# A change to a kernel

A Trainium2 kernel in raw Bass. Each change is traced through the code before it is run; then its result is given, and at the end why.

## The inputs

From the reference program:

~~~python
D_MODEL = 1024
BATCH = 1
SEQ = 256
DEPTH = 1
DEC_BATCH = 8
DEC_SEQ = 1
PAST_LEN = 2048
PAGE_SIZE = 128
N_BRANCH = 4
BR_WIDTH = D_MODEL // 2
N_GROUPS = 4
GROUP_CH = BR_WIDTH // N_GROUPS
CHUNK = 128
CONV_B_WIDTH = 3
POOL_WINDOWS = (2, 4, 8, 16)
POOL_STATE = max(POOL_WINDOWS) - 1
CONF_WIDTH = 31
N_EXPERTS = 64
TOP_K = 8
N_EXPERT_GROUPS = 8
TOPK_GROUPS = 4
D_EXPERT = D_MODEL // 4
D_SHARED = D_EXPERT
ROUTED_SCALE = 2.5
EPS = 1e-6
A_COLS = 2 * BR_WIDTH
B_COLS = 3 * BR_WIDTH
C_COLS = BR_WIDTH
D_COLS = 2 * BR_WIDTH
G_COLS = N_BRANCH * D_MODEL
IN_COLS = A_COLS + B_COLS + C_COLS + D_COLS + G_COLS
IN_SPLITS = (A_COLS, A_COLS + B_COLS, A_COLS + B_COLS + C_COLS, A_COLS + B_COLS + C_COLS + D_COLS)
kernel_name = "hybrid_gated_conv_pool_chunkmlp_moe_decoder_step"
~~~

The reference program's inputs, by name, type and shape:

~~~text
x_prompt: float32 [1, 256, 1024]
x_sample: float32 [8, 1, 1024]
state_conv: float32 [1, 8, 2, 512]
state_pool: float32 [1, 8, 15, 512]
state_conf: float32 [1, 8, 30, 512]
c_prompt: float32 [1, 1024]
c_sample: float32 [8, 1024]
ada_w: float32 [1, 1024, 6144]
ada_b: float32 [1, 6144]
norm1_g: float32 [1, 1024]
norm2_g: float32 [1, 1024]
w_in: float32 [1, 1024, 8192]
sgu_ln_g: float32 [1, 512]
sgu_ln_b: float32 [1, 512]
sgu_w: float32 [1, 4, 128, 128]
sgu_b: float32 [1, 4, 128]
conv_w: float32 [1, 3, 512]
pool_w: float32 [1, 4, 128, 128]
pool_scale: float32 [1, 512]
conf_w: float32 [1, 31, 512]
conf_b: float32 [1, 512]
conf_ln_g: float32 [1, 512]
conf_ln_b: float32 [1, 512]
w_branch: float32 [1, 4, 512, 1024]
w_out: float32 [1, 1024, 1024]
router_w: float32 [1, 1024, 64]
router_bias: float32 [1, 64]
e_gate: float32 [1, 64, 1024, 256]
e_up: float32 [1, 64, 1024, 256]
e_down: float32 [1, 64, 256, 1024]
s_gate: float32 [1, 1024, 256]
s_up: float32 [1, 1024, 256]
s_down: float32 [1, 256, 1024]
final_g: float32 [1024]
~~~

## The kernel

This version passes the check below. Parts that the changes do not touch are left out, as marked.

~~~python
from contextlib import ExitStack
import numpy as np
import concourse.bass as bass
from concourse import mybir
F32 = mybir.dt.float32
F32R = mybir.dt.float32r
I32 = mybir.dt.int32
BF16 = mybir.dt.bfloat16
ALU = mybir.AluOpType
ACT = mybir.ActivationFunctionType
AX = mybir.AxisListType
P = 128
D = 1024
KT = D // P
BR = D // 2
CT = BR // P
SEQ = 256
NS = 8
TOK = SEQ + NS
TILES = [(0, P), (P, P), (2 * P, NS)]
NC_ROWS = NS + 1
# ... lines 22 to 25 left out
FE = D // 4
EPS = 1e-6
ROUTED_SCALE = 2.5
BLK = 512
UNIT = BLK // 2
ADA_TILE = 32
ADA_COLS = BLK // 4
# ... lines 33 to 42 left out
FIRST_BRANCH = SPLIT_AT["win", 8 + 2 * BR_ORDER[0], 0]
PER_BRANCH = 6
# ... lines 45 to 50 left out
def jobs_of_mixer():
# ... lines 52 to 54 left out
    for kind, j in BLOCKS:
# ... lines 56 to 68 left out
        elif kind == "win":
# ... lines 70 to 77 left out
        elif kind == "br":
# ... lines 79 to 108 left out
ROUNDS = -(-TOK // CAP)
UNROLL = 4
NPARAM = 8
HALF = CAP // 2
# ... lines 113 to 118 stand in the diff
def bass_decoder_step(nc, x_prompt, x_sample, state_conv, state_pool, state_conf, c_prompt, c_sample,
                      ada_w, ada_b, norm1_g, norm2_g, w_in, sgu_ln_g, sgu_ln_b, sgu_w, sgu_b,
                      conv_w, pool_w, pool_scale, conf_w, conf_b, conf_ln_g, conf_ln_b,
                      w_branch, w_out, router_w, router_bias, e_gate, e_up, e_down,
# ... lines 123 to 125 left out
    with ExitStack() as ctx:
        def sb(name, shape, dt=F32):
            return ctx.enter_context(nc.sbuf_tensor(name, shape, dt))
        twins = {}
        def sb_twin(name, shape):
            t = sb(name, shape)
            at = nc.sbuf_base - 4 * int(np.prod(shape[1:]))
            twins[name] = nc.alloc_sbuf_tensor_at(name + "_r", shape, F32R, offset=at)
            return t
        def as_r(ap):
            return bass.AP(tensor=twins[ap.tensor.name], offset=ap.offset, ap=ap.ap)
        def sem(name):
            return ctx.enter_context(nc.semaphore(name))
        psum = ctx.enter_context(nc.psum_tensor("psum", [P, NBANK, 512], F32))
        wexp = sb_twin("wexp", [P, UNROLL, SLOTF])
# ... lines 141 to 144 left out
        def take(n):
            at = used[0]
            used[0] += n
            assert used[0] <= 2 * SLOTF
            return early[:, at:at + n]
# ... lines 150 to 158 left out
        convH = take(CT * NS * HC).rearrange("p (c s h) -> p c s h", c=CT, h=HC)
        poolH = take(CT * NS * HP).rearrange("p (c s h) -> p c s h", c=CT, h=HP)
        confH = take(CT * NS * HF).rearrange("p (c s h) -> p c s h", c=CT, h=HF)
# ... lines 162 to 168 stand in the diff
        AT_V = CT * TOK
        AT_LN, AT_SGU = AT_V + 3 * BR, AT_V + 5 * BR
        dcv = mid[:, 0:CT * TOK].rearrange("p (c t) -> p c t", c=CT)
        v_sb = mid[:, AT_V:AT_LN].rearrange("p (t c) -> p t c", t=3)
        lnv = mid[:, AT_LN:AT_SGU].rearrange("p (a c) -> p a c", a=2)
        sgub, poolw, wsT = [mid[:, AT_SGU + n * BR:AT_SGU + (n + 1) * BR].rearrange("p (g q) -> p g q", g=CT) for n in range(3)]
        crow = mid[0:NC_ROWS, 0:D]
# ... lines 176 to 181 stand in the diff
        rtb = sb("rtb", [P, NE])
        cT = sb("cT", [P, KT, NC_ROWS])
        prm = sb("prm", [P, CT, NPROW])
        S1 = sb("S1", [P, KT, NC_ROWS])
        G1 = sb("G1", [P, KT, NC_ROWS])
# ... lines 187 to 192 left out
        sel8 = sb("sel8", [NC_ROWS, P])
# ... lines 194 to 232 left out
        y_rows = mT[:, :, :].rearrange("p k t -> p (k t)")[:, 0:2 * D].rearrange("p (b d) -> p b d", b=2)
        xg = [xn[:, 0, :], xn[:, 1, :], xn[:, 2, :], bc[:, 2, :]]
        used[0] = 0
# ... lines 236 to 242 stand in the diff
        posm_job = in_mid(3 * NE).rearrange("p (t e) -> p t e", t=3)
        tab_job = in_mid(3 * NE * LISTC // 2).bitcast(BF16).rearrange("p (t e c) -> p t e c", t=3, c=LISTC)
        oh_job = in_mid(3 * P).bitcast(BF16).rearrange("p (b t c) -> p b t c", b=2, t=3)
# ... lines 246 to 256 left out
        squares = early[:, AT_CGP:AT_CGP + D]
# ... lines 258 to 264 left out
        sh_part = mTf[:, 1056:1056 + D].rearrange("p (h n) -> p h n", h=2)
# ... lines 266 to 271 left out
        names = """cnt_ready ld_c ya_ready v_stored sh_load ld_mod2 consts tables_zero x2_sq
                   sh_down_load h2_stored up_done down_done shared_done x_xt x_w even_load moe_done
                   fin_ready out_done pool_chain ld_stage wg_masked states_done w_hi w_lo h2_ready
                   lst_ready xt_done dma_may_go scatter_row_ready ys_act ys_dve x2_ready
                   ld_fin x_idx x_gat x_y x_sc even_taken fin_samples st_stored c_silu
                   x_norm h_split v_ready ws_ready ld_param pooled_ready g2_rows dconv_ready sq_ready
                   y_split m_split sel_ready oh_ready list_done shared_taken act_ready
# ... lines 279 to 285 stand in the diff
        scattered = [sem(f"scattered{b}") for b in range(2)]
        gu_full = [sem(f"gu_full{s}") for s in range(UNROLL)]
        down_full = [sem(f"down_full{s}") for s in range(UNROLL)]
        def col(c, r, n=P):
# ... lines 290 to 294 left out
        def free(ins, name):
            return ins.then_inc(bank_free[bank_of(name)[0]], 1)
# ... lines 297 to 299 left out
        def rows_of(i, t, n, a, b):
            return mod[0:n, i * D + a:i * D + b] if t == 2 else bc[0:n, i, a:b]
        def need(eng, sem_, value):
            if not isinstance(value, int) or value > 0:
                eng.wait_ge(sem_, value)
        def unit_source(kind, j, h):
# ... lines 306 to 308 left out
            at = j * BLK + h * UNIT
            return w[0, :, at:at + UNIT].rearrange("(k p) n -> p k n", p=P)
# ... lines 311 to 314 left out
        def low(u, q):
            view = unit_view(u)
            n = view.shape[2] // 2
            return view[:, :, q * n:(q + 1) * n]
# ... lines 319 to 327 left out
            eng.wait_ge(ring_full[i % RING], 16 * (i // RING + 1))
        w_gu = [wexp[:, s, 0:4096].rearrange("p (a k f) -> p k a f", a=2, k=KT) for s in range(UNROLL)]
        w_dn = [wexp[:, s, 4096:6144].rearrange("p (j n) -> p j n", j=2) for s in range(UNROLL)]
        def is_large(i, j):
# ... lines 332 to 337 stand in the diff
        fin_y = wexp[:, 1, :].rearrange("p (a t d) -> p a t d", a=2, t=3)
        def extra_passes(eng, step):
            eng.wait_ge(S["cnt_ready"], 1)
            longest = eng.value_load(cnt_i[0:1, 0:1], min_val=0, max_val=TOK)
# ... lines 342 to 347 left out
        def _(sp):
            sp.dma_start(crow[0:NS], c_sample).then_inc(S["ld_c"], 16)
            sp.dma_start(crow[NS:NC_ROWS], c_prompt).then_inc(S["ld_c"], 16)
# ... lines 351 to 355 left out
            def load_parameters():
                await_full(sp, ("modT", 3))
                load(mod[:, :], ada_b[0:1, 2 * D:].to_broadcast([NC_ROWS, 4 * D]), "ld_mod2")
# ... lines 359 to 371 left out
                load(bc[0:NC_ROWS, 2, :], norm2_g.to_broadcast([NC_ROWS, D]), "ld_param")
            for j in range(4):
                load_ada(j)
            for i, u in enumerate(SPLIT):
# ... lines 376 to 382 left out
                n, at = divmod(i - FIRST_BRANCH, PER_BRANCH)
                if i >= FIRST_BRANCH:
                    if (n, at) == (0, 3):
# ... lines 386 to 389 left out
                    if 0 < n < 4 and at == 2:
                        await_full(sp, ("ada", 3 + 2 * n))
                        load_ada(4 + 2 * n)
                    if n < 4 and at == 5:
# ... lines 394 to 406 left out
            def rows_of_expert(view, e):
                return view[e] if isinstance(e, int) else view[bass.ds(e, 1)].rearrange("e p n -> (e p) n")
            def expert_of(i, j):
                if isinstance(i, int) and i == 0:
                    return j
                at = UNROLL * i + j
                entry = order_i[0:1, at:at + 1] if isinstance(i, int) else order_i[0:1, bass.ds(at, 1)]
                return sp.value_load(entry, min_val=0, max_val=NE - 1)
            def load_gate_up(e, s):
                sp.dma_start(wexp[:, s, 0:2048], rows_of_expert(gate_v, e)).then_inc(gu_full[s], 16)
                sp.dma_start(wexp[:, s, 2048:4096], rows_of_expert(up_v, e)).then_inc(gu_full[s], 16)
# ... lines 418 to 428 left out
            def reload(i, s):
                n = UNROLL * i + s
                e = expert_of(i, s)
                sp.wait_ge(S["up_done"], n - 3)
                load_gate_up(e, s)
                pi, ps = (i if s else i - 1), (s - 1) % UNROLL
                if isinstance(pi, int) and pi == 0:
                    return
                before = expert_of(pi, ps)
                sp.wait_ge(S["down_done"], 2 * (n - 4))
                load_down(before, ps)
            sp.wait_ge(S["order_ready"], 1)
# ... lines 441 to 451 left out
            def extra(r, e, n):
                sp.wait_ge(S["x_xt"], n + 1)
                for at, view in ((0, gate_v), (2048, up_v), (4096, down_v)):
                    sp.dma_start(wexp[:, 0, at:at + 2048], view[bass.ds(e, 1)].rearrange("e p n -> (e p) n")).then_inc(S["x_w"], 16)
# ... lines 456 to 471 left out
        def _(pool):
            n_chain = [0]
            def link(ins):
                n_chain[0] += 1
                ins.then_inc(S["pool_chain"], 1)
# ... lines 477 to 527 left out
            def gather(i, j):
# ... lines 529 to 531 left out
                pool.sem_inc(S["dma_may_go"], 1)
# ... lines 533 to 536 left out
            def scatter(i, j):
# ... lines 538 to 542 left out
                pool.sem_inc(S["dma_may_go"], 1)
# ... lines 544 to 551 left out
            g.dma_start(fing, final_g.rearrange("(a d) -> a d", a=1).to_broadcast([P, D])).then_inc(S["ld_fin"], 16)
# ... lines 553 to 567 left out
            def extra(r, e, n):
                pool.wait_ge(S["x_idx"], n + 1)
                pool.sem_inc(S["dma_may_go"], 1)
# ... lines 571 to 574 left out
                pool.sem_inc(S["dma_may_go"], 1)
# ... lines 576 to 580 left out
            pool.sem_inc(S["moe_done"], 1)
# ... lines 582 to 590 left out
        def _(pe):
# ... lines 592 to 596 left out
            def full(ins, name):
                ins.then_inc(bank_full[bank_of(name)[0]], 1)
            def parts(kind, j, h, q=None):
# ... lines 600 to 603 left out
                return (as_r(high_room(u).rearrange("p (q k n) -> p k q n", q=2, k=KT)),
                        as_r(unit_view(u).rearrange("p k (q n) -> p k q n", q=2)))
            def mm3(out, a, b, start, stop):
                for x, y in ((0, 0), (0, 1), (1, 0)):
                    last = mm(out, a[x], b[y], start=start and x == y == 0, stop=stop and x == 1)
                return last
# ... lines 610 to 614 left out
            for k in range(KT):
                last = turn(out[:, k * NC_ROWS:(k + 1) * NC_ROWS], crow[:, k * P:(k + 1) * P], NC_ROWS)
            full(last, "cT")
            def ada(j):
# ... lines 619 to 622 left out
                for k in range(KT):
                    for q in range(4):
                        last = mm(out[q * ADA_TILE:q * ADA_TILE + NC_ROWS, 0:ADA_COLS], cT[:, k, :], w[:, k, q * ADA_COLS:(q + 1) * ADA_COLS],
                                  start=(k == 0), stop=(k == KT - 1), tile_position=(0, q * ADA_TILE))
                full(last, ("ada", j))
            def turn_mod(j):
                await_freed(pe, ("ada", j))
                out = claim(("modT", j))
                for c in range(CT):
                    last = turn(out[:, c * NC_ROWS:(c + 1) * NC_ROWS], mod[:, (CT * j + c) * P:(CT * j + c + 1) * P], NC_ROWS)
# ... lines 633 to 638 left out
            pe.wait_ge(S["ld_prow"], 7 * 16)
# ... lines 640 to 652 left out
            def spread(i):
                for h in range(2):
                    out = claim(("bc", i, h))
                    at = i * D + h * BLK
                    full(mm(out, sel8[:, :], mod[:, at:at + BLK], start=True, stop=True), ("bc", i, h))
            def columns(j, names):
                for c, name in enumerate(names):
                    w = parts("win", j, c // 2, c % 2)
                    out = claim(name)
                    for k in range(KT):
                        if (j, c) == (1, 0):
                            pe.wait_ge(S["h_split"], k + 1)
                        last = mm3(out[:, 0:TOK], [x[:, k, :] for x in w], [as_r(hT_hi[:, k, :]), as_r(hT[:, k, :])],
                                   start=(k == 0), stop=(k == KT - 1))
                    full(last, name)
            def state(name, made_of, src, at, n):
                await_freed(pe, made_of)
                out = claim(name)
                for c in range(CT):
                    last = turn(out[0:n, c * P:(c + 1) * P], src[:, c, at:at + n], P)
# ... lines 673 to 712 left out
            for n, k in enumerate(BR_ORDER):
# ... lines 714 to 729 left out
                for d in range(KT):
# ... lines 731 to 734 left out
                    at = d % 2 * P
                    for c in range(CT):
                        last = mm3(out[:, 0:TOK], [x[:, c, at:at + P] for x in w], [as_r(y_hi[:, c, :]), as_r(ybr[:, k, c, :])],
# ... lines 738 to 744 left out
            def turn_h(t):
                t0, n = TILES[t]
                pe.wait_ge(S["h2_ready"], MIX_ORDER.index(t) + 1)
                for h in range(2):
                    out = claim(("h2T", t, h))
                    for k in range(4 * h, 4 * h + 4):
                        last = turn(out[:, (k % 4) * n:(k % 4 + 1) * n], xn[0:n, t, k:D:KT], n)
                    full(last, ("h2T", t, h))
            for t, j in MIX_JOBS:
                t0, n = TILES[t]
                out = claim(("mix", t, j))
                for h in range(2):
                    w = parts("out", j, h)
                    for k in range(KT):
                        if (t, j, h) == (2, 0, 0):
                            pe.wait_ge(S["m_split"], k + 1)
                        last = mm3(out[0:n, h * UNIT:(h + 1) * UNIT].rearrange("p (q n) -> p q n", q=2), [as_r(m_hi[:, k, t0:t0 + n]), as_r(mT[:, k, t0:t0 + n])],
# ... lines 762 to 777 left out
            def shared_product(name, a, j):
                out = claim((name, j))
                for k in range(KT):
                    last = mm(out[:, 0:TOK], sh_gu[:, k, a, j:FE:2], hT[:, k, :], start=(k == 0), stop=(k == KT - 1))
# ... lines 782 to 794 left out
            def token_list(i, j):
# ... lines 796 to 799 left out
                sorted_ = not (isinstance(i, int) and i == 0)
                hot, c = (oh_job, LISTC) if sorted_ else (oh, 2)
                for t in range(3):
                    rhs = (tab_job if sorted_ else tab)[:, t, :, :].rearrange("p e c -> p (e c)")
                    rhs = rhs[:, c * e:c * e + c] if isinstance(e, int) else rhs[:, bass.ds(c * e, c)]
# ... lines 805 to 826 left out
            def turn_rows(i, j):
                e = UNROLL * i + j
                pe.wait_ge(gathered[j], 16 * (i + 1))
                need(pe, S["xgt_act"], e)
                need(pe, S["xgt_dve"], e)
                for k in range(KT):
                    n = P if k == 0 else rows_used(i, j)
                    last = turn(psum[:, 5 + k // 4, (k % 4) * P:(k % 4) * P + n], xg[j][0:n, k:D:KT], n)
                last.then_inc(S["xt_done"], 1)
            def up(i, j, ks):
                e = UNROLL * i + j
                x, w = xgT[j % 2], w_gu[j]
                if ks[0] == 0:
                    pe.wait_ge(S["xgt_act"], e + 1)
                    pe.wait_ge(S["xgt_dve"], e + 1)
# ... lines 842 to 848 stand in the diff
                        last = mm(psum[0:HALF, j % 2, 0:FE], x[:, k, 0:HALF], w[:, k, 1], start=(k == 0), stop=(k == KT - 1), tile_position=(0, 0))
                if ks[-1] == KT - 1:
                    last.then_inc(S["up_done"], 1)
            def turn_act(i, j):
                e = UNROLL * i + j
                pe.wait_ge(S["act_ready"], e + 1)
                need(pe, S["actT_ready"], e)
                for h in range(2):
                    n = P if h == 0 else rows_used(i, j)
                    last = turn(psum[:, 2, h * P:h * P + n], act[0:n, j % 2, h:FE:2], n)
                last.then_inc(S["tact_done"], 1)
            def down(i, j):
                e = UNROLL * i + j
                a, w = actT[:, j % 2], w_dn[j]
                pe.wait_ge(S["actT_ready"], e + 1)
                pe.wait_ge(down_full[j], 16 * (i + 1))
                if isinstance(e, int) and e == 0:
                    pe.wait_ge(S["shared_taken"], 6)
                need(pe, S["ys_act"], e)
                if is_large(i, j):
# ... lines 869 to 882 left out
            def turn_for_sort():
                pe.wait_ge(S["sort_in"], 1)
                for t in range(3):
                    last = turn(psum[:, 2, t * P:(t + 1) * P], slot_gate[:, t].rearrange("p a e -> p (a e)"), P)
                last.then_inc(S["sort_turned"], 1)
            def sort():
                pe.wait_ge(S["sort_back"], 1)
                pe.wait_ge(S["sort_rank"], 1)
                for t in range(3):
                    mm(psum[:, 2, t * P:(t + 1) * P], slot_gate_T[:, t, :], to_job[:].rearrange("p a e -> p (a e)"), start=True, stop=True)
                mm(psum[:, 2, 3 * P:3 * P + NE], expert[:, :], to_job[:, 0, :], start=True, stop=True).then_inc(S["sort_out"], 1)
            def body(i, first=False, last=False):
                for j in range(UNROLL):
# ... lines 896 to 898 left out
                    if prev:
                        if first and j == 1:
                            pe.wait_ge(S["job_ready"], 1)
# ... lines 902 to 923 left out
            def extra(r, e, n):
# ... lines 925 to 930 left out
                for k in range(KT):
                    last = turn(psum[:, 5 + k // 4, (k % 4) * P:(k % 4 + 1) * P], xg[0][:, k:D:KT], P)
# ... lines 933 to 935 left out
                for k in range(KT):
                    last = mm(psum[:, 0, :], xgT[0][:, k, :], w_gu[0][:, k], start=(k == 0), stop=(k == KT - 1))
                last.then_inc(S["x_gu"], 1)
                pe.wait_ge(S["x_act"], n + 1)
                for h in range(2):
                    last = turn(psum[:, 2, h * P:(h + 1) * P], act[:, 0, h:FE:2], P)
# ... lines 942 to 949 left out
        def _(ac):
            n_chain = [0]
            def link(ins):
                n_chain[0] += 1
                ins.then_inc(S["act_chain"], 1)
# ... lines 955 to 957 left out
            F = nc.scalar.activation
            load(x_sb[:, 0:2, :], x_prompt[0].rearrange("(t p) d -> p t d", p=P), "ld_x")
            load(x_sb[0:NS, 2, :], x_sample[:, 0, :], "ld_x")
            load(mod[:, 0:2 * D], ada_b[0:1, 0:2 * D].to_broadcast([NC_ROWS, 2 * D]), "ld_mod")
            ac.wait_ge(S["ld_c"], 32)
            F(crow[:, :], crow[:, :], ACT.Silu).then_inc(S["c_silu"], 1)
            load(prow[R_CONFW:R_CONFW + 31], conf_w[0], "ld_prow")
            load(prow[R_CONVW:R_CONVW + 3], conv_w[0], "ld_prow")
            for r, p in ((R_CONFB, conf_b), (R_CLNG, conf_ln_g), (R_CLNB, conf_ln_b), (R_PSC, pool_scale)):
                load(prow[r:r + 1], p, "ld_prow")
            load(prow[R_N1G:R_N1G + 2], norm1_g.rearrange("a (r c) -> (a r) c", r=2), "ld_prow")
            def row_norm(src_sem, value, done):
                ac.wait_ge(src_sem, value)
                for t, (t0, n) in enumerate(TILES):
                    last = F(xn[0:n, t, :], x_sb[0:n, t, :], ACT.Square, accum_out=st[0:n, t, 0:1])
                link(last)
                F(st[:, :, 1], st[:, :, 0], ACT.Sqrt, scale=1.0 / D, bias=epsc[:, 0:1]).then_inc(done, 1)
# ... lines 975 to 977 left out
            def split_until(end):
                for m in range(n_split[0], min(end, 2 * len(SPLIT))):
# ... lines 980 to 984 left out
                    elif u == ("out", 0, 1):
                        await_full(ac, ("pr", 1, KT - 1))
                    elif m < AHEAD:
# ... lines 988 to 991 left out
                    F(as_r(high(u, q)), low(u, q), ACT.Copy).then_inc(S["w_hi"], 1)
# ... lines 993 to 995 left out
            def h_high(k):
                ac.wait_ge(S["h_prompt"], k + 1)
                ac.wait_ge(S["h_ready"], k + 1)
                F(as_r(hT_hi[:, k, :]), hT[:, k, :], ACT.Copy).then_inc(S["h_hi"], 1)
            for half in range(2):
                ac.wait_ge(S["g1_ready"], half + 1)
                for k in range(4 * half, 4 * half + 4):
                    b = await_full(ac, ("hT", k))
                    F(hT[:, k, 0:SEQ], b[:, 0:SEQ], ACT.Identity, scale=G1[:, k, NS:NC_ROWS], bias=S1[:, k, NS:NC_ROWS]).then_inc(S["h_prompt"], 1)
# ... lines 1005 to 1010 left out
            def z_out(j, func, dst, reader):
                for c in range(CT):
# ... lines 1013 to 1016 left out
                    free(F(dst(c), b[:, 0:TOK], func), ("z", j, c))
            def state_rows(name, rows, h, prompt, sample):
                b = await_full(ac, name)
                free(F(rows[0:h + NS, :], b[0:h + NS, :], ACT.Copy), name)
# ... lines 1021 to 1025 left out
            for c in range(CT):
                while_pe_on("win", 6, c // 2, c % 2)
                if c == 1:
                    ac.wait_ge(S["v_mean"], 1)
                    F(st[:, :, 6], st[:, :, 5], ACT.Sqrt, bias=epsc[:, 0:1]).then_inc(S["v_std"], 1)
            state_rows("st_conf", st_conf, HF, conf_p, conf_s)
            z_out(3, ACT.Copy, lambda c: tmpT[:, c, :], 6)
# ... lines 1033 to 1037 left out
            z_out(5, ACT.Copy, lambda c: zcP[:, c, HP:], None)
# ... lines 1039 to 1042 left out
            def spread_out(i):
                for h in range(2):
# ... lines 1045 to 1047 left out
                    free(F(bc[:, i, h * BLK:(h + 1) * BLK], b[:, :], ACT.Copy), ("bc", i, h))
            def split_y(n, k):
# ... lines 1050 to 1055 left out
                elif k != 2:
                    ac.wait_ge(S["ya_ready" if k == 0 else "yd_ready"], CT)
                F(as_r(y_hi), ybr[:, k], ACT.Copy).then_inc(S["y_hi_ready"], 1)
            def merged_high(q):
                ac.wait_ge(S["mrg_ready"], q + 1)
                F(as_r(m_hi[:, 2 * q:2 * q + 2, :]), mT[:, 2 * q:2 * q + 2, :], ACT.Copy).then_inc(S["m_hi_ready"], 1)
            for n, k in enumerate(BR_ORDER):
                if n < 3:
                    split_y(n, k)
                else:
                    await_freed(ac, "cmean")
                    F(tmpT[:, :, :], dcv[:, :, :], ACT.Square).then_inc(S["sq_ready"], 1)
                if n:
                    spread_out(n - 1)
                for d in range(KT):
# ... lines 1071 to 1074 left out
                    free(F(sg[:, d, :], b[:, 0:TOK], ACT.Sigmoid), ("zg", k, d))
                    if n == 3 and d == 3:
                        b = await_full(ac, "cvar")
                        free(F(stat[:, 0, :], b[:, 0:TOK], ACT.Sqrt, bias=epsc[:, 0:1]), "cvar")
                    if n == 3 and d == 5:
                        ac.wait_ge(S["dn_ready"], 1)
                        for c in range(CT):
                            F(ybr[:, 3, c, :], dcv[:, c, :], ACT.Silu, scale=col(c, R_CLNG), bias=col(c, R_CLNB)).then_inc(S["yd_ready"], 1)
# ... lines 1083 to 1089 left out
            def h2_out(t):
                t0, n = TILES[t]
                for h in range(2):
                    b = await_full(ac, ("h2T", t, h))
                    free(F(hT[:, 4 * h:4 * h + 4, t0:t0 + n], b[:, 0:4 * n].rearrange("p (k c) -> p k c", k=4), ACT.Copy), ("h2T", t, h))
            for m, t in enumerate(MIX_ORDER):
                t0, n = TILES[t]
                ac.wait_ge(S["x2_ready"], X2_AT[t])
                link(F(squares[0:n, :], x_sb[0:n, t, :], ACT.Square, accum_out=st[0:n, t, 0:1]))
                F(st[0:n, t, 1:2], st[0:n, t, 0:1], ACT.Sqrt, scale=1.0 / D, bias=epsc[0:n, 0:1]).then_inc(S["x2_sq"], 1)
# ... lines 1100 to 1103 left out
            for t, (t0, n) in enumerate(TILES):
                last = F(sc[0:n, t, :], b[0:n, t * NE:(t + 1) * NE], ACT.Sigmoid)
            free(last, "logit")
            spread_out(3)
            for j in range(2):
                b = await_full(ac, ("shared_gate", j))
                free(F(sh_silu[:, j, :], b[:, 0:TOK], ACT.Silu), ("shared_gate", j))
            def rows_out(i, j):
                e = UNROLL * i + j
# ... lines 1113 to 1118 stand in the diff
                n = rows_used(i, j)
                ac.wait_ge(S["tact_done"], e + 1)
                need(ac, S["down_done"], 2 * e - 2)
                F(actT[:, j % 2, :, 0:n], psum[:, 2, 0:2 * P].rearrange("p (h c) -> p h c", h=2)[:, :, 0:n], ACT.Copy).then_inc(S["actT_ready"], 1)
            def gate_out(i, j):
                e = UNROLL * i + j
                n = rows_used(i, j)
                ac.wait_ge(S["up_done"], e + 1)
                need(ac, S["act_ready"], e - 1)
                F(silu[0:n, j % 2, :], psum[CAP - n:CAP, j % 2, 0:FE] if n < CAP else psum[:, j % 2, 0:FE], ACT.Silu).then_inc(S["silu_ready"], 1)
            def y_out(i, j):
                e = UNROLL * i + j
                n = rows_used(i, j)
# ... lines 1132 to 1148 stand in the diff
            body(1)
            body(2)
            with ac.Fori(3, NE // UNROLL - 1) as i:
# ... lines 1152 to 1155 left out
            def extra(r, e, n):
                ac.wait_ge(S["x_gu"], n + 1)
                F(silu[:, 0, :], psum[:, 0, 0:FE], ACT.Silu).then_inc(S["x_silu"], 1)
                ac.wait_ge(S["x_tact"], n + 1)
                F(actT[:, 0], psum[:, 2, 0:2 * P].rearrange("p (h c) -> p h c", h=2), ACT.Copy).then_inc(S["x_actT"], 1)
            F(sqrt_first[:], epsc[:], ACT.Sqrt)
            extra_passes(ac, extra)
            for t, (t0, n) in enumerate(TILES):
                if t == 2:
                    ac.wait_ge(S["fin_samples"], 1)
                else:
                    ac.wait_ge(S["fin_red"], t + 1)
                link(F(xn[0:n, t, :], x_sb[0:n, t, :], ACT.Square, accum_out=st[0:n, t, 0:1]))
                F(st[0:n, t, 1:2], st[0:n, t, 0:1], ACT.Sqrt, scale=1.0 / D, bias=epsc[0:n, 0:1]).then_inc(S["fin_sq"], 1)
        @block.vector
        def _(ve):
            n_chain = [0]
            V = nc.vector
            def mark(ins):
                n_chain[0] += 1
                ins.then_inc(S["dve_chain"], 1)
                return n_chain[0]
            def link(ins):
                ve.wait_ge(S["dve_chain"], mark(ins))
# ... lines 1180 to 1195 left out
            free(V.tensor_copy(cT[:].rearrange("p k r -> p (k r)"), b[:, 0:KT * NC_ROWS]), "cT")
            n_low = [0]
            def lows_until(end):
                for m in range(n_low[0], min(end, 2 * len(SPLIT))):
                    u, q = SPLIT[m // 2], m % 2
                    ve.wait_ge(S["w_hi"], m + 1)
                    V.tensor_tensor(as_r(low(u, q)), low(u, q), as_r(high(u, q)).bitcast(F32), ALU.subtract).then_inc(S["w_lo"], 1)
# ... lines 1203 to 1205 left out
            def ada_out(j):
                b = await_full(ve, ("ada", j))
                for q in range(4):
                    at = (j if j < 4 else j - 4) * BLK + q * ADA_COLS
                    last = V.tensor_tensor(mod[:, at:at + ADA_COLS], b[q * ADA_TILE:q * ADA_TILE + NC_ROWS, 0:ADA_COLS], mod[:, at:at + ADA_COLS], ALU.add)
                free(last, ("ada", j))
            def shift_out(j):
                b = await_full(ve, ("modT", j))
                free(V.tensor_copy(S1[:, CT * j:CT * (j + 1), :].rearrange("p k r -> p (k r)"), b[:, 0:CT * NC_ROWS]), ("modT", j))
            def gain_out(j):
                b = await_full(ve, ("modT", j))
                gain = prm[:, :, R_N1G + j - 2:R_N1G + j - 1].to_broadcast([P, CT, NC_ROWS])
                ins = V.scalar_tensor_tensor(G1[:, CT * (j - 2):CT * (j - 1), :], b[:, 0:CT * NC_ROWS].rearrange("p (c r) -> p c r", c=CT), 1.0, gain,
                                             ALU.add, ALU.mult)
                free(ins, ("modT", j))
                await_freed(ve, ("modT", j))
                ve.sem_inc(S["g1_ready"], 1)
            def h_low(k):
                ve.wait_ge(S["h_hi"], k + 1)
                V.tensor_tensor(as_r(hT[:, k, :]), hT[:, k, :], as_r(hT_hi[:, k, :]).bitcast(F32), ALU.subtract).then_inc(S["h_split"], 1)
# ... lines 1226 to 1231 left out
            ve.wait_ge(S["ld_mod"], 16)
# ... lines 1233 to 1263 left out
            def v_scaled(t):
                n = TILES[t][1]
                free(V.tensor_scalar(v_sb[0:n, t, :], psum[0:n, bank_of(("vt", t))[0], :], st[0:n, t, 4:5], st[0:n, t, 7:8], ALU.subtract, ALU.mult), ("vt", t))
# ... lines 1267 to 1276 left out
            def short_taps(h):
                for c in range(CT):
# ... lines 1279 to 1283 left out
                    else:
                        ve.wait_ge(S["dve_chain"], short[c])
                        V.scalar_tensor_tensor(ybr[:, 1, c, 0:SEQ], cgP[:, c, h:h + SEQ], w, ybr[:, 1, c, 0:SEQ], ALU.mult, ALU.add)
                        short[c] = mark(V.scalar_tensor_tensor(ybr[:, 1, c, SEQ:], past, w, ybr[:, 1, c, SEQ:], ALU.mult, ALU.add))
            def pooled(c):
# ... lines 1289 to 1297 left out
                V.scalar_tensor_tensor(ybr[:, 2, c, win - 1:SEQ], src[:, HP + win - 1:HP + SEQ], 1.0 / win, own[:, win - 1:], ALU.mult, ALU.subtract)
                link(V.tensor_tensor(src[:, HP:HP + win - 1], src[:, HP:HP + win - 1], rc[:, 0:win - 1], ALU.mult))
                V.tensor_tensor(ybr[:, 2, c, 0:win - 1], src[:, HP:HP + win - 1], own[:, 0:win - 1], ALU.subtract)
# ... lines 1301 to 1307 left out
                V.scalar_tensor_tensor(ybr[:, 2, c, SEQ:], part, 1.0 / win, new, ALU.mult, ALU.subtract).then_inc(S["pooled_ready"], 1)
            taps = [0] * CT
            def conf_taps(h):
                for c in range(CT):
# ... lines 1312 to 1314 left out
                    else:
                        ve.wait_ge(S["dve_chain"], taps[c])
# ... lines 1317 to 1366 left out
            for c in range(CT):
                b = await_full(ve, ("z", 2, c))
                ve.wait_ge(S["dve_chain"], short[c])
# ... lines 1370 to 1388 left out
            def merged_low(q):
                d = 2 * q
                ve.wait_ge(S["m_hi_ready"], q + 1)
                V.tensor_tensor(as_r(mT[:, d:d + 2, :]), mT[:, d:d + 2, :], as_r(m_hi[:, d:d + 2, :]).bitcast(F32), ALU.subtract).then_inc(S["m_split"], 2)
# ... lines 1393 to 1397 left out
            for n, k in enumerate(BR_ORDER):
                if n == 3:
                    b = await_full(ve, "cmean")
                    free(V.tensor_tensor(dcv[:, :, :], dcv[:, :, :], b[:, 0:TOK].unsqueeze(1).to_broadcast([P, CT, TOK]), ALU.subtract), "cmean")
# ... lines 1402 to 1417 left out
                if n == 2:
                    ve.wait_ge(S["dve_chain"], n_chain[0])
                    ve.sem_inc(S["dconv_ready"], 1)
                ve.wait_ge(S["y_hi_ready"], n + 1)
                V.tensor_tensor(as_r(ybr[:, k]), ybr[:, k], as_r(y_hi).bitcast(F32), ALU.subtract).then_inc(S["y_split"], 1)
                for d in range(KT):
# ... lines 1424 to 1427 left out
                    if d == 3:
                        ada_out(5 + 2 * n)
                        if n == 2:
                            await_freed(ve, ("ada", 9))
                            V.scalar_tensor_tensor(mod[:, 2 * D:3 * D], mod[:, 2 * D:3 * D], 1.0, bc[0:NC_ROWS, 2, :], ALU.add, ALU.mult).then_inc(S["g2_rows"], 1)
                    if d % 2 == 0:
                        continue
                    if n:
                        await_freed(ve, ("pr", k, d))
                        ins = V.tensor_tensor(mT[:, d - 1:d + 1, :], mT[:, d - 1:d + 1, :], sg[:, d - 1:d + 1, :], ALU.add)
                        ins.then_inc(S["mrg_ready"] if n == 3 else S["sg_used"], 1)
# ... lines 1439 to 1443 left out
                if 0 < n < 3:
                    ve.wait_ge(S["sg_used"], n * KT // 2)
            assert next_tap[0] == HF + 1
# ... lines 1447 to 1450 left out
            for t, j in MIX_JOBS:
# ... lines 1452 to 1461 left out
                mark(V.tensor_tensor(xn[0:n, t, :], x_sb[0:n, t, :], rows_of(2, t, n, 0, D), ALU.mult))
                ve.wait_ge(S["x2_sq"], m + 1)
                link(V.reciprocal(st[0:n, t, 2:3], st[0:n, t, 1:2]))
                V.scalar_tensor_tensor(xn[0:n, t, :], xn[0:n, t, :], st[0:n, t, 2:3], rows_of(1, t, n, 0, D), ALU.mult, ALU.add).then_inc(S["h2_ready"], 1)
# ... lines 1466 to 1509 left out
            def one_hot(i, j):
                e = UNROLL * i + j
                n = rows_used(i, j)
                at, hot = (posm, oh) if isinstance(i, int) and i == 0 else (posm_job, oh_job)
                need(ve, S["list_done"], e - 1)
                for t in range(3):
                    p = at[:, t, e:e + 1] if isinstance(e, int) else at[:, t, bass.ds(e, 1)]
                    last = V.tensor_scalar(hot[:, j % 2, t, 0:n], iota_f[:, 0:n], p, None, ALU.is_equal)
                last.then_inc(S["oh_ready"], 1)
            def list_out(i, j):
# ... lines 1520 to 1525 left out
                if isinstance(i, int) and i == 0:
# ... lines 1527 to 1535 left out
                n = rows_used(i, j)
                V.tensor_copy(scatter_row[0:n, j, :], idx[0:n, j, :]).then_inc(S["scatter_row_ready"], 1)
            def rows_out(i, j):
                e = UNROLL * i + j
# ... lines 1540 to 1545 stand in the diff
                ve.wait_ge(S["silu_ready"], e + 1)
                need(ve, S["tact_done"], e - 1)
                n = rows_used(i, j)
                b = psum[:, j % 2, FE:2 * FE] if n == CAP else psum[0:n, j % 2, 0:FE]
# ... lines 1550 to 1557 left out
            def sort_in():
# ... lines 1559 to 1563 left out
                V.tensor_copy(slot_gate[:, :, 1, :], tab[:, :, :, 1]).then_inc(S["sort_in"], 1)
# ... lines 1565 to 1571 left out
                last.then_inc(S["sort_rank"], 1)
                ve.wait_ge(S["sort_turned"], 1)
                V.tensor_copy(slot_gate_T.rearrange("p t c -> p (t c)"), psum[:, 2, 0:3 * P]).then_inc(S["sort_back"], 1)
            def sort_out():
                ve.wait_ge(S["sort_out"], 1)
                V.tensor_copy(order_i[:], psum[0:1, 2, 3 * P:3 * P + NE]).then_inc(S["order_ready"], 1)
                b = psum[:, 2, 0:3 * P].rearrange("p (t a e) -> p t a e", t=3, a=2)
                V.tensor_copy(posm_job, b[:, :, 0, :])
                link(V.tensor_copy(tab_job[:, :, :, 2], b[:, :, 1, :]))
                link(V.tensor_tensor(rest, b[:, :, 1, :], tab_job[:, :, :, 2], ALU.subtract))
                link(V.tensor_copy(tab_job[:, :, :, 3], rest))
# ... lines 1583 to 1597 stand in the diff
                    if prev:
                        y_out(pi, pj)
                    else:
                        sort_out()
                        one_hot(i + 1, j)
# ... lines 1603 to 1605 left out
            def take_shared():
                await_freed(ve, ("bc", 3, 1))
                for t, (t0, n) in enumerate(TILES):
                    for h in range(2):
# ... lines 1610 to 1614 left out
                        if h:
                            ve.wait_ge(S["dve_chain"], n_chain[0])
# ... lines 1617 to 1638 left out
            def extra(r, e, n):
                for t in range(3):
                    last = V.tensor_scalar(oh[:, 0, t, :], iota_f[:], posm[:, t, bass.ds(e, 1)], float(-CAP * r), ALU.subtract, ALU.is_equal)
# ... lines 1642 to 1646 left out
                V.tensor_copy(xgT[0], psum[:, 5:7, :].rearrange("p b (k c) -> p (b k) c", k=4)).then_inc(S["x_xgt"], 1)
                ve.wait_ge(S["x_silu"], n + 1)
                V.scalar_tensor_tensor(act[:, 0, :], psum[:, 0, FE:2 * FE], gcol[:, 0, :], silu[:, 0, :], ALU.mult, ALU.mult).then_inc(S["x_act"], 1)
# ... lines 1650 to 1653 left out
            for t, (t0, n) in enumerate(TILES):
                link(V.tensor_tensor(fin_y[0:n, 0, t], fin_y[0:n, 0, t], rows_of(3, t, n, 0, D), ALU.mult))
                V.tensor_tensor(x_sb[0:n, t, :], x_sb[0:n, t, :], fin_y[0:n, 0, t], ALU.add).then_inc(S["even_taken"], 1)
            extra_passes(ve, extra)
            for t in range(2):
                n = TILES[t][1]
                ve.wait_ge(fin_ld[t], 16)
                link(V.tensor_tensor(fin_y[0:n, 1, t], fin_y[0:n, 1, t], rows_of(3, t, n, 0, D), ALU.mult))
                ve.wait_ge(S["even_taken"], t + 1)
                V.tensor_tensor(x_sb[0:n, t, :], x_sb[0:n, t, :], fin_y[0:n, 1, t], ALU.add).then_inc(S["fin_red"], 1)
            ve.wait_ge(S["ld_fin"], 16)
            for t, (t0, n) in enumerate(TILES):
                ve.wait_ge(S["fin_sq"], t + 1)
# ... lines 1667 to 1673 left out
_OUTS = [(1, SEQ, D), (NS, 1, D), (1, 1, HC, BR), (1, 1, HP, BR), (1, 1, HF, BR),
         (1, NS, HC, BR), (1, NS, HP, BR), (1, NS, HF, BR), (1, NS, 1, BR)]
def kernel(**inputs):
# ... lines 1677 to 1686 left out
    args.append(nc.dram_tensor("h_table", (TOK, D), F32, kind="Internal").ap())
    args.append(nc.dram_tensor("y_even", (TOK, D), F32, kind="Internal").ap())
    args.append(nc.dram_tensor("y_odd", (TOK, D), F32, kind="Internal").ap())
# ... lines 1690 to 1692 left out
~~~

## The check

Each version is built for the chip and then run in the instruction-level simulator with its race detector on. The run must end, and the outputs must be finite and agree with the reference within bounds. A version can fail by a data race, a semaphore race, a deadlock, NaN or inf, wrong values, a read of memory that it has not written, or a refusal by the build. The simulator fills memory that was never written with NaN and refuses most reads of bytes that still belong to an earlier tile.

## Change 1, to the kernel above

~~~diff
--- before.py
+++ after.py
@@ -113,6 +113,9 @@
 FIXED = 4
 LARGE = 2 * UNROLL + (NE - 2 * UNROLL) // 2
 RANK_SCALE = float(1 << 20)
+FIRST_SPLIT = 2
+PIECES = 3
+KS = 2 * PIECES
 SLOTF = 2 * KT * FE + 2 * D
 LISTC = 6
 TOK_HI = 256
@@ -162,7 +165,8 @@
         x_sb = sb("x_sb", [P, 3, D])
         xn = sb_twin("xn", [P, 3, D])
         hT = sb_twin("hT", [P, KT, TOK])
-        mod = sb("mod", [NC_ROWS, 4 * D])
+        mod_room = sb_twin("mod_room", [P, 4 * D])
+        mod = mod_room[0:NC_ROWS, :]
         bc = sb("bc", [P, 4, D])
         mT = sb_twin("mT", [P, KT, TOK])
         mid = sb_twin("mid", [P, 5 * D + 64])
@@ -176,6 +180,8 @@
         ada_room = [rooms[:, a * KT * BLK:(a + 1) * KT * BLK] for a in range(3)] + [early[:, 0:KT * BLK], mid[:, AT_V:AT_V + KT * BLK]]
         sh_gu = mid[:, CT * TOK:CT * TOK + 2 * KT * FE].rearrange("p (a k f) -> p k a f", a=2, k=KT)
         xgT = [mid[:, at:at + D].rearrange("p (k c) -> p k c", k=KT) for at in (0, 4 * D)]
+        xg_high = mid[:, 3 * D:3 * D + KS * P].rearrange("p (k c) -> p k c", k=KS)
+        gu_high = mod_room[:, 0:KS * 2 * FE].rearrange("p (k a f) -> p k a f", k=KS, a=2)
         w00 = sb("w00", [NS, CT])
         wdiag = sb("wdiag", [NS, CT, NS])
         rtw = sb("rtw", [P, KT, NE])
@@ -236,7 +242,7 @@
         def in_mid(n):
             at = CT * TOK + used[0]
             used[0] += n
-            assert at + n <= 4 * D
+            assert at + n <= 3 * D
             return mid[:, at:at + n]
         slot_gate = in_mid(6 * NE).rearrange("p (t a e) -> p t a e", t=3, a=2)
         slot_gate_T = in_mid(3 * P).rearrange("p (t c) -> p t c", t=3)
@@ -279,7 +285,7 @@
                     tact_done x_oh x_list x_xgt x_gu x_act x_tact x_actT
                    x_dn act_chain ld_x x_sq g1_ready h_prompt h_ready h_hi v_mean
                    v_std y_hi_ready dn_ready yd_ready mrg_ready m_hi_ready
-                   silu_ready x_silu fin_red fin_sq dve_chain ld_mod sg_used  xgt_act xgt_dve actT_ready sort_in sort_rank sort_turned sort_back sort_out job_ready order_ready ld_prow""".split()
+                   silu_ready x_silu fin_red fin_sq dve_chain ld_mod sg_used  xgt_act xgt_dve actT_ready sort_in sort_rank sort_turned sort_back sort_out job_ready order_ready ld_prow xg_hi gu_hi gu_lo""".split()
         S = {n: sem(n) for n in names}
         fin_ld = [sem(f"fin_ld{t}") for t in range(3)]
         gathered = [sem(f"gathered{b}") for b in range(UNROLL)]
@@ -332,6 +338,12 @@
             return isinstance(i, int) and i < 2 or j % 2 == 0
         def rows_used(i, j):
             return CAP if is_large(i, j) else HALF
+        def is_split(i, j):
+            return not (isinstance(i, int) and i < FIRST_SPLIT) and j % 2 == 0
+        def pieces_until(i, j, p):
+            return PIECES * (2 * (i - FIRST_SPLIT) + j // 2) + p + 1
+        def gu_piece(view, p):
+            return view[:, 2 * p:2 * p + 2]
         gate_v = e_gate[0].rearrange("e (p k) f -> e p (k f)", k=KT)
         up_v = e_up[0].rearrange("e (p k) f -> e p (k f)", k=KT)
         down_v = e_down[0].rearrange("e (p j) n -> e p (j n)", j=2)
@@ -842,7 +854,12 @@
                     pe.wait_ge(gu_full[j], 32 * (i + 1))
                     need(pe, S["act_ready"], e - 1)
                 for k in ks:
-                    if is_large(i, j):
+                    if is_split(i, j) and k < KS:
+                        if k % 2 == 0:
+                            pe.wait_ge(S["gu_lo"], pieces_until(i, j, k // 2))
+                        last = mm3(psum[:, j % 2, :].rearrange("p (a f) -> p a f", a=2), [as_r(xg_high[:, k, :]), as_r(x[:, k, :])],
+                                   [as_r(gu_high[:, k]), as_r(w[:, k])], start=(k == 0), stop=(k == KT - 1))
+                    elif is_large(i, j):
                         last = mm(psum[:, j % 2, :].rearrange("p (a f) -> p a f", a=2), x[:, k, :], w[:, k], start=(k == 0), stop=(k == KT - 1))
                     else:
                         mm(psum[HALF:CAP, j % 2, 0:FE], x[:, k, 0:HALF], w[:, k, 0], start=(k == 0), stop=(k == KT - 1), tile_position=(0, HALF))
@@ -1113,6 +1130,14 @@
                 n = rows_used(i, j)
                 ac.wait_ge(S["xt_done"], e + 1)
                 need(ac, S["up_done"], e - 1)
+                if is_split(i, j):
+                    for h in range(2):
+                        k = min(4, KS - 4 * h)
+                        ins = F(as_r(xg_high[:, 4 * h:4 * h + k, :]), psum[:, 5 + h, 0:k * P].rearrange("p (k c) -> p k c", k=k), ACT.Copy)
+                        ins.then_inc(S["xg_hi"], 1)
+                    ac.wait_ge(S["xg_hi"], 2 * (2 * (i - FIRST_SPLIT) + j // 2) + 2)
+                    ac.sem_inc(S["xgt_act"], 1)
+                    return
                 F(xgT[j % 2][:, 0:4, 0:n], psum[:, 5, :].rearrange("p (k c) -> p k c", k=4)[:, :, 0:n], ACT.Copy).then_inc(S["xgt_act"], 1)
             def act_out(i, j):
                 e = UNROLL * i + j
@@ -1132,17 +1157,32 @@
                 ac.wait_ge(S["down_done"], 2 * e + 1)
                 need(ac, scattered[j % 2], 16 * (2 * i + j // 2))
                 F(y_rows[0:n, j % 2, 0:BLK], psum[CAP - n:CAP, 3, :], ACT.Copy).then_inc(S["ys_act"], 1)
+            def gu_highs(i, j, ps):
+                if not is_split(i, j):
+                    return
+                e = UNROLL * i + j
+                if ps[0] == 0:
+                    ac.wait_ge(gu_full[j], 32 * (i + 1))
+                    ac.wait_ge(S["up_done"], e - 1)
+                for p in ps:
+                    F(as_r(gu_piece(gu_high, p)), gu_piece(w_gu[j], p), ACT.Copy).then_inc(S["gu_hi"], 1)
             def body(i, first=False, last=False):
                 for j in range(UNROLL):
                     prev = not (first and j == 0)
                     pi, pj = (i if j else i - 1), (j - 1) % UNROLL
+                    ahead = (i if j < 2 else i + 1), 2 - j // 2 * 2
+                    more = not (last and j >= 2)
                     if prev:
                         act_out(pi, pj)
+                    if more and j % 2:
+                        gu_highs(*ahead, (2,))
                     gate_out(i, j)
                     if not (last and j == UNROLL - 1):
                         rows_out(i if j < 3 else i + 1, (j + 1) % UNROLL)
                     if prev:
                         y_out(pi, pj)
+                    if more and j % 2 == 0:
+                        gu_highs(*ahead, (0, 1))
             await_full(ac, ("shared_up", 1))
             rows_out(0, 0)
             body(0, first=True)
@@ -1540,6 +1580,15 @@
                 n = rows_used(i, j)
                 ve.wait_ge(S["xt_done"], e + 1)
                 need(ve, S["up_done"], e - 1)
+                if is_split(i, j):
+                    for h in range(2):
+                        k = min(4, KS - 4 * h)
+                        ve.wait_ge(S["xg_hi"], 2 * (2 * (i - FIRST_SPLIT) + j // 2) + h + 1)
+                        ins = V.tensor_tensor(as_r(xgT[0][:, 4 * h:4 * h + k, :]), psum[:, 5 + h, 0:k * P].rearrange("p (k c) -> p k c", k=k),
+                                              as_r(xg_high[:, 4 * h:4 * h + k, :]).bitcast(F32), ALU.subtract)
+                    ins = V.tensor_copy(xgT[0][:, KS:KT, :], psum[:, 6, (KS - 4) * P:4 * P].rearrange("p (k c) -> p k c", k=KT - KS))
+                    ins.then_inc(S["xgt_dve"], 1)
+                    return
                 V.tensor_copy(xgT[j % 2][:, 4:8, 0:n], psum[:, 6, :].rearrange("p (k c) -> p k c", k=4)[:, :, 0:n]).then_inc(S["xgt_dve"], 1)
             def gated(i, j):
                 e = UNROLL * i + j
@@ -1583,15 +1632,28 @@
                 link(V.tensor_tensor(rest, rest, tab_job[:, :, :, 3], ALU.subtract))
                 V.tensor_copy(tab_job[:, :, :, 4], rest).then_inc(S["job_ready"], 1)
                 ve.wait_ge(S["job_ready"], 1)
+            def gu_lows(i, j, ps):
+                if not is_split(i, j):
+                    return
+                for p in ps:
+                    ve.wait_ge(S["gu_hi"], pieces_until(i, j, p))
+                    V.tensor_tensor(as_r(gu_piece(w_gu[j], p)), gu_piece(w_gu[j], p), as_r(gu_piece(gu_high, p)).bitcast(F32),
+                                    ALU.subtract).then_inc(S["gu_lo"], 1)
             def body(i, first=False, last=False):
                 for j in range(UNROLL):
                     prev = not (first and j == 0)
                     pi, pj = (i if j else i - 1), (j - 1) % UNROLL
+                    ahead = (i if j < 2 else i + 1), 2 - j // 2 * 2
+                    more = not (last and j >= 2)
+                    if more and j % 2:
+                        gu_lows(*ahead, (0, 1))
                     if not prev:
                         sort_in()
                     elif not last:
                         one_hot(i + 1, j)
                     keep_scatter_row(i, j)
+                    if more and j % 2:
+                        gu_lows(*ahead, (2,))
                     gated(i, j)
                     if not (last and j == UNROLL - 1):
                         rows_out(i if j < 3 else i + 1, (j + 1) % UNROLL)
~~~

### Trace

1. The hunks, in order.
 - Constants: `FIRST_SPLIT = 2`, `PIECES = 3`, `KS = 6`.
 - `mod` becomes rows 0:9 of the twinned `mod_room` [128, 4096].
 - `xg_high` is a view of `mid` columns 3072:3840. `gu_high` is a view of `mod_room` columns 0:3072.
 - The `in_mid` limit falls from 4096 to 3072.
 - Semaphores `xg_hi`, `gu_hi`, `gu_lo` are added.
 - Helpers `is_split`, `pieces_until`, `gu_piece` are added.
 - PE `up`: split experts run `mm3` for k < 6, into bank 0.
 - ACT `rows_out`: copies banks 5 and 6 to `xg_high`, then increments `xgt_act` with `sem_inc`.
 - ACT `gu_highs` is added, with its place in `body`.
 - DVE `rows_out` subtracts into `xgT[0]`.
 - DVE `gu_lows` is added, with its place in `body`.

2. Space. The old `mod` was [9, 4096] fp32, 16 KiB per partition, reserved on all 128 partitions anyway. `mod_room` is also 16 KiB and its twin lies at the same offset. There is no growth.

3. Does `in_mid` still satisfy `assert at + n <= 3 * D`? The base is 4·264 = 1056. The printed takes are 384 (`slot_gate`), 384 (`slot_gate_T`), 192 (`posm_job`), 3·64·6/2 = 576 (`tab_job`) and 384 (`oh_job`), together 1920. The end is 2976, at most 3072. Lines 246 to 256 are left out; a further take above 96 columns there would trip the assert. `rest` (192 columns if it came from here) has its definition unseen. The printed takes pass.

4. Overlap in `mid`. `xgT` covers 0:1024 and 4096:5120, `in_mid` 1056:2976, `xg_high` 3072:3840, all disjoint. `sh_gu` covers 1056:5152, but `shared_product` reads it before the expert loop. The first `xg_high` write is for expert 8, behind `xt_done` 9 and `up_done` 7, on the PE queue after those products.

5. Overlap in `mod_room`. `gu_high` needs 6·512 = 3072 columns. Does anything still read `mod` columns 0:3072 in the expert loop? `rows_of(i, t, n, a, b)` reads `mod` at `i * D` for t = 2. Both the final section and `spread(3)` use i = 3, columns 3072:4096. Rows 1 and 2 are read while `h2_ready` is made, which precedes routing. Disjoint. All 128 partitions of `gu_high` are written by ACT before any read of it, so the never-loaded partitions 9:128 are not read unwritten.

6. Operands. `as_r` looks up the tensor's name: `mid`, `wexp` and `mod_room` all have twins. `mm3` writes [128, 2, 256] = 512 fp32 columns, one bank. `a` = [hi, lo] of x, `b` = [hi, lo] of w. The start flag appears only for k = 0 at x = y = 0; k = 6 and 7 go through the plain `mm`, and stop falls at k = 7. One group, one `first_mm`, so the Trainium skill's rule for an accumulation chain is met. Every fp32r operand for k < 6 is written through `as_r`: `xg_high` and `gu_high` by ACT, `xgT[0]` and `w_gu[j]` by DVE. `xgT[0]` columns 6:8 are copied as plain fp32 and read as such. The DVE subtraction has one PSUM input, and all operands start at partition 0.

7. PSUM banks 5 and 6 are now read by both ACT and DVE. Can they meet? ACT reads bank 5 (k 0:4), increments `xg_hi`, then bank 6 (columns 0:256), increments again. DVE waits `+ h + 1`: it reads bank 5 only after the first ACT read is complete and bank 6 only after the second. For expert 8 the values are 1 and 2; for expert 10, 3 and 4; for expert 62, 2·27 + 1 = 55 and 56. While DVE is on bank 5 ACT is on bank 6. The skill's PSUM page makes same-bank reads an error; here they are ordered.

8. `xgt_act` has two kinds of increment: on completion of `F` for experts that are not split, and `sem_inc` for split ones. Can they be confused? ACT's `rows_out(e)` waits `xt_done` e+1, and PE's `turn_rows(e)` had needed `xgt_act` ≥ e. So the preceding increment has always landed. The `sem_inc` stands behind `xg_hi` 2n+2, so both copies are complete. DVE's `xgt_dve` rides on the last of three instructions in its FIFO queue.

9. Reuse of `xg_high` and `xgT[0]`: both `rows_out` versions need `up_done` ≥ e−1, so expert e−2, the previous user, is complete. Expert 8 waits 7, covering 6, whose `xgT[0]` was written by ACT and DVE under the old path.

10. Order of pieces. ACT at j = 0 issues (i, 2) pieces 0, 1; at j = 1, piece 2; at j = 2 and 3 the same for (i+1, 0). First trip: body(1), j = 2 gives expert 8, `gu_hi` 1, 2, then 3 at j = 3. Body(2), j = 0: `pieces_until(2, 2, 0)` = 3·1 + 1 = 4. A middle trip, i = 3, j = 0: 3·2 + 1 = 7. Last: (15, 2), pieces 82 to 84, at j = 0 and 1 of body 15; `more` is false for j ≥ 2 there. DVE follows the same order and PE waits the same numbers on `gu_lo`.

11. Reuse of weights. `gu_highs` waits `gu_full[j]` ≥ 32(i+1), the full count of two loads, and `up_done` ≥ e−1, so PE has finished e−2 on `gu_high`; DVE's reads of it precede that `up`. DVE overwrites `w_gu[j]` only after `gu_hi`, the completed copy. The next load of that slot waits `up_done` n−3, hence the `up` that waited for all three `gu_lo` pieces. Expert 9's `up` uses another slot.

12. Deadlock? At ACT's step 4i, `gate_out` already waited `up_done` 4i+1, which is e−1 for e = 4i+2. SP loads e after `up_done` 4i−1 and earlier `down_done` counts of 2·(4i−3); both are already met. DVE's pieces 0, 1 at step 4i+1 need only ACT's step 4i, whose `y_out(4i-1)` needs PE's down of 4i−1 and an older scatter. Piece 2 on ACT follows `act_out(4i)`, which needs `turn_act(4i)` and DVE's `gated(4i)`, a step earlier. DVE issues `one_hot(i+1, 1)` before waiting for piece 2, so the PE token list that needs it does not wait for that piece. ACT's `gate_out(4i+1)` does not wait for the lows, since expert 4i+1 is not split. PE's order inside `body` is left out (lines 896 to 923); with any order in which step j holds `up(j)` and the previous expert's turn, no cycle appears.

13. Later use. `extra` reloads `wexp` slot 0 and rewrites `xgT[0]` as fp32; `fin_y` is in slot 1. Neither reads a stale low part. The dropped product is low times low, which is small.

14. Weighing. No printed line gives a fault. The riskiest new access is the in-place low part in `w_gu`, closed by `gu_hi` before it and `gu_lo` before `up`, with `up_done` before the reload. The shared banks 5 and 6 are closed by `ve.wait_ge(S["xg_hi"], ...)`. What remains open is the tight `in_mid` limit with some lines left out. The forecast is a pass.

Verdict before the run: it passes the check (chance of passing: 82 in 100).

### Result

The version passed the check. It also gave the right result on a Trainium2 chip.

## Why change 1 passed

A near version read memory that it had not written, or went out of bounds:

~~~text
RuntimeError: Attempt to read data for sbuf tensor mod_room (id: 13) accessed memory that's potentially conflicting with
  - mod_room_r_52 (line 135, 
~~~

From that version to this one (the hunks that bear on the fault; 4 others are left out):

~~~diff
--- before.py
+++ after.py
@@ -115,5 +115,6 @@
 RANK_SCALE = float(1 << 20)
 FIRST_SPLIT = 2
-PIECES = 4
+PIECES = 3
+KS = 2 * PIECES
 SLOTF = 2 * KT * FE + 2 * D
 LISTC = 6
@@ -180,6 +181,6 @@
         sh_gu = mid[:, CT * TOK:CT * TOK + 2 * KT * FE].rearrange("p (a k f) -> p k a f", a=2, k=KT)
         xgT = [mid[:, at:at + D].rearrange("p (k c) -> p k c", k=KT) for at in (0, 4 * D)]
-        xg_high = mid[:, 3 * D:4 * D].rearrange("p (k c) -> p k c", k=KT)
-        gu_high = mod_room[:, :].rearrange("p (k a f) -> p k a f", k=KT, a=2)
+        xg_high = mid[:, 3 * D:3 * D + KS * P].rearrange("p (k c) -> p k c", k=KS)
+        gu_high = mod_room[:, 0:KS * 2 * FE].rearrange("p (k a f) -> p k a f", k=KS, a=2)
         w00 = sb("w00", [NS, CT])
         wdiag = sb("wdiag", [NS, CT, NS])
@@ -1176,6 +1178,4 @@
                         gu_highs(*ahead, (2,))
                     gate_out(i, j)
-                    if more and j % 2:
-                        gu_highs(*ahead, (3,))
                     if not (last and j == UNROLL - 1):
                         rows_out(i if j < 3 else i + 1, (j + 1) % UNROLL)
~~~

The easiest place to break was `mod_room`, which the change gives two owners. `mod` still holds modulation rows that are read after the expert loop. For the sample tile t = 2, `rows_of(3, t, n, 0, D)` reads `mod[0:n, 3 * D:4 * D]`, columns 3072:4096. Meanwhile ACT writes weight high parts into the same buffer under the twin's name, through `as_r(gu_piece(gu_high, p))`.

The view `gu_high = mod_room[:, 0:KS * 2 * FE]` stops at 6·2·256 = 3072, exactly below those rows. The other printed indices read through `rows_of`, 1 and 2, serve `h2_ready` before routing.

The near version took `mod_room[:, :]` with `PIECES = 4`. Its piece 3 (k = 6, 7) covered columns 3072:4096, and `gu_highs(*ahead, (3,))` wrote it. Its message names a read of `mod_room` conflicting with `mod_room_r_52`, the twin. The likely reader is the final section's `rows_of(3, t, n, 0, D)` at t = 2, though the truncated message does not name the instruction. Reads of `gu_high` itself go through `as_r`, so they carry the twin's name.

The deciding rule, that most reads of bytes that still belong to another tensor's name are refused, comes from the message and the check. The bytes themselves would also have been replaced by weights. k = 6 and 7 now take the plain `mm`, needing no high part.

The trace in hindsight. The forecast was right. Step 5 decided it: it asked whether columns 0:3072 of `mod` are still read in the loop and placed the i = 3 rows at 3072:4096, which is the boundary the near version crossed. No step that decides the result is false. Step 10 is loose at its middle trip: 7 is piece 0 of expert (3, 0), which body(2) issues at j = 2, while trip 3 at its own j = 0 issues (3, 2), whose piece 0 is 3·3 + 1 = 10. Step 14 ranked the in-place low part in `w_gu` as riskiest, while the near run points to step 5's boundary.

Step 3 left open the takes hidden in omitted lines (96 columns spare); the build passing settles that the assert held. Step 12 rested on an omitted PE order and found no cycle; the simulator run ended without a deadlock. Step 5 also relied on no omitted reader of `mod` columns 0:3072 during the loop, and the simulator raised none.

To carry over. When a change reuses a live buffer as scratch through a twin view, list every later read under the old name and check in columns that the new view overlaps no still-needed one, including reads after the loop.
